# A change to a kernel

A Trainium2 kernel in Tile for eight cores. Each change is traced through the code before it is run; then its result is given, and at the end why.

## The inputs

From the reference program:

~~~python
D_MODEL = 1024
BATCH = 1
SEQ = 512
DEPTH = 1
HEAD_DIM = 64
ATT_Q_HEADS = 8
ATT_KV_HEADS = 2
ATT_GROUP = ATT_Q_HEADS // ATT_KV_HEADS
WINDOW = 128
ROPE_THETA = 10000.0
SGU_HEADS = 8
SGU_CHUNK = 128
ATT_WIDTH = ATT_Q_HEADS * HEAD_DIM
KV_WIDTH = ATT_KV_HEADS * HEAD_DIM
SGU_WIDTH = SGU_HEADS * HEAD_DIM
MIX_WIDTH = ATT_WIDTH + SGU_WIDTH
IN_COLS = ATT_WIDTH + 2 * KV_WIDTH + 2 * SGU_WIDTH
SPLITS = (ATT_WIDTH, ATT_WIDTH + KV_WIDTH, ATT_WIDTH + 2 * KV_WIDTH,
          ATT_WIDTH + 2 * KV_WIDTH + SGU_WIDTH)
PEER_HEADS = 8
PEER_N_KEYS = 128
PEER_N_EXPERTS = PEER_N_KEYS * PEER_N_KEYS
PEER_TOPK = 16
PEER_QDIM = 256
PEER_TOKEN_BLOCK = 128
EPS = 1e-6
kernel_name = "hybrid_sgu_swa_sink_peer_block"
_drawn_inputs = setup_float32
def setup_float32(seed: int = 0) -> dict:
    key = jax.random.key(0)
    ks = jax.random.split(key, 24)
    f32 = jnp.float32
    L, D = DEPTH, D_MODEL
    nrm = lambda k, shape, s: jax.random.normal(k, shape, f32) * s
    gain = lambda k, shape: 1.0 + 0.05 * jax.random.normal(k, shape, f32)
    return {
        "x": jax.random.normal(ks[0], (BATCH, SEQ, D), f32),
        "c": jax.random.normal(ks[1], (BATCH, D), f32),
        "w_ada": nrm(ks[2], (L, D, 6 * D), 0.5 * D ** -0.5),
        "b_ada": nrm(ks[3], (L, 6 * D), 0.02),
        "g_pre_mix": gain(ks[4], (L, D)),
        "g_post_mix": gain(ks[5], (L, D)),
        "g_pre_ffn": gain(ks[6], (L, D)),
        "g_post_ffn": gain(ks[7], (L, D)),
        "w_in": nrm(ks[8], (L, D, IN_COLS), D ** -0.5),
        "w_s": nrm(ks[9], (L, SGU_HEADS, SGU_CHUNK, SGU_CHUNK), SGU_CHUNK ** -0.5),
        "b_s": 1.0 + nrm(ks[10], (L, SGU_HEADS, SGU_CHUNK), 0.02),
        "sgu_ln_g": gain(ks[11], (L, SGU_HEADS, HEAD_DIM)),
        "sgu_ln_b": nrm(ks[12], (L, SGU_HEADS, HEAD_DIM), 0.02),
        "sinks": nrm(ks[13], (L, ATT_Q_HEADS), 0.5),
        "g_att_out": gain(ks[14], (L, ATT_WIDTH)),
        "g_sgu_out": gain(ks[15], (L, SGU_WIDTH)),
        "w_out": nrm(ks[16], (L, MIX_WIDTH, D), MIX_WIDTH ** -0.5),
        "w_query": nrm(ks[17], (L, D, PEER_HEADS * PEER_QDIM), D ** -0.5),
        "sub_keys": nrm(ks[18], (L, PEER_HEADS, 2, PEER_N_KEYS, PEER_QDIM // 2), (PEER_QDIM // 2) ** -0.5),
        "expert_down": nrm(ks[19], (L, PEER_N_EXPERTS, D), D ** -0.5),
        "expert_up": nrm(ks[20], (L, PEER_N_EXPERTS, D), PEER_HEADS ** -0.5),
    }
def setup_float32(seed=0):
    import zlib
    import numpy as np
    out = dict(_drawn_inputs(seed))
    spreads = {}
    factors = {'g_post_ffn': 4.131, 'b_s': 3.058, 'sgu_ln_b': 3.895, 'sinks': 7.413}
    for name, (base, spread) in spreads.items():
        noise = np.random.default_rng([zlib.crc32(name.encode()), seed]).standard_normal(out[name].shape)
        drawn = base * np.exp(spread * noise) if base else spread * noise
        out[name] = __import__('jax').numpy.asarray(drawn.astype(out[name].dtype))
    for name, factor in factors.items():
        out[name] = (out[name] * factor).astype(out[name].dtype)
    return out
def setup_inputs():
    return {k: jnp.asarray(v).astype(jnp.bfloat16) for k, v in setup_float32(0).items()}
~~~

## The kernel

This version passes the check below.

~~~python
import numpy as np
from contextlib import ExitStack
import concourse.bass as bass
from concourse import mybir
from concourse.kernels.custom_comms.mesh import tile_mesh_allgather_device, tile_mesh_alltoall_device
BF = mybir.dt.bfloat16
F32 = mybir.dt.float32
F16 = mybir.dt.float16
U32 = mybir.dt.uint32
ALU = mybir.AluOpType
AF = mybir.ActivationFunctionType
AX = mybir.AxisListType
ET = mybir.EngineType
GRP = [list(range(8))]
EPS = 1e-6
def input_shard_spec():
    e = ("core_a", "core_b", "hbm")
    return {
        "w_ada": (None, e, None),
        "c": (None, e),
        "w_s": (None, e, None, None),
        "b_s": (None, e, None),
        "sgu_ln_g": (None, e, None),
        "sgu_ln_b": (None, e, None),
        "sinks": (None, e),
        "expert_down": (None, e, None),
        "expert_up": (None, e, None),
    }
def _const_f32():
    inv = 10000.0 ** (-np.arange(32, dtype=np.float32) / 32)
    ang = np.arange(512, dtype=np.float32)[:, None] * inv[None, :].astype(np.float32)
    cs = np.stack([np.cos(ang), np.sin(ang)], 1).astype(np.float32)
    return cs.reshape(4, 128, 2, 32).transpose(1, 2, 0, 3).reshape(128, 256)
def _const_bf():
    ident = np.eye(128, dtype=np.float32)
    iota = np.broadcast_to(np.arange(128, dtype=np.float32), (128, 128))
    q = np.arange(128)[:, None]
    k = np.arange(256)[None, :] - 128
    diff = q - k
    valid = (diff >= 0) & (diff < 128)
    m1 = np.where(valid, 0.0, -1e30)
    m0 = np.where(valid & (k >= 0), 0.0, -1e30)
    triu = (np.arange(128)[:, None] <= np.arange(128)[None, :]).astype(np.float32)
    bones = np.zeros((128, 128), np.float32)
    bones[:64, :64] = 1.0 / 512
    bones[64:, 64:] = 1.0 / 512
    ones = np.full((128, 128), 1.0 / 1024, np.float32)
    sel = np.zeros((128, 16), np.float32)
    sel[np.arange(128), np.arange(128) % 16] = 1.0
    return np.concatenate([ident, iota, triu, bones, ones, sel, m0, m1], axis=1)
def kernel(tc, ins, outs):
    with tc.manual_schedule(engines={ET.PE, ET.Activation, ET.DVE, ET.SP}):
        _body(tc, ins, outs)
def _body(tc, ins, outs):
    import ml_dtypes
    nc = tc.nc
    V, S, P, T = nc.vector, nc.scalar, nc.gpsimd, nc.tensor
    SP = nc.sync
    cf_d = nc.inline_tensor(_const_f32(), name="cf_tab")
    cb_d = nc.inline_tensor(_const_bf().astype(ml_dtypes.bfloat16), name="cb_tab")
    e1d = nc.dram_tensor("e1d", [8, 64, 128], F32)
    NM2 = 11
    NW4 = 22
    with ExitStack() as ctx:
        cp = ctx.enter_context(tc.sbuf_pool(name="cp", bufs=1))
        wp = ctx.enter_context(tc.sbuf_pool(name="wp", bufs=1))
        pt = ctx.enter_context(tc.psum_pool(name="pt", bufs=2))
        pb = ctx.enter_context(tc.psum_pool(name="pb", bufs=2))
        mctx = ExitStack()
        pm = mctx.enter_context(tc.psum_pool(name="pm", bufs=1))
        def w4(shape, dt, name):
            return wp.tile(shape, dt, name=name, tag="w4", bufs=NW4)
        def m2(shape, dt, name):
            return wp.tile(shape, dt, name=name, tag="m2", bufs=NM2)
        def m1_(shape, dt, name):
            return wp.tile(shape, dt, name=name, tag="m1", bufs=7)
        def bank(shape, dt=F32, name="bk"):
            return pb.tile(shape, dt, name=name, tag="b")
        def tbank(shape, dt=F32, name="tk"):
            return pt.tile(shape, dt, name=name, tag="t")
        gtile = cp.tile([1, 16], F32, name="gtile")
        gate_n = [0]
        def gate(src):
            j = gate_n[0]
            gate_n[0] += 1
            SP.dma_start(out=gtile[0:1, j:j + 1], in_=src)
        pid = SP.partition_id()
        vpid = V.partition_id()
        NCB = 128 * 5 + 16 + 512
        rows = cp.tile([96, 128], BF, name="rows")
        cb = cp.tile([128, NCB], BF, name="cb")
        cf = cp.tile([128, 256], F32, name="cf")
        wadv = ins["w_ada"][0]
        cpt = cp.tile([128, 1], BF, name="cpt")
        S.dma_start(out=cpt[:], in_=ins["c"][0].unsqueeze(1))
        wada1 = w4([128, 2048], BF, "wada1")
        SP.dma_start(out=wada1[:], in_=wadv[:, 0:2048])
        SP.dma_start(out=cb[:], in_=cb_d[:])
        xv = ins["x"][0].rearrange("(b p) d -> p b d", p=128)
        xt = []
        for b2 in range(2):
            t = w4([128, 2, 1024], BF, f"x{b2}")
            S.dma_start(out=t[:], in_=xv[:, 2 * b2:2 * b2 + 2, :])
            xt += [t[:, 0], t[:, 1]]
        S.dma_start(out=rows[0:48, :], in_=ins["b_ada"][0].rearrange("(r c) -> r c", c=128))
        win = wp.tile([128, 8, 320], BF, name="win")
        wv = ins["w_in"][0].rearrange("(k p) c -> p k c", p=128)
        for j, b in enumerate((0, 512, 640, 768, 1280)):
            off = (pid // 4) * 64 + b if j in (1, 2) else pid * 64 + b
            SP.dma_start(out=win[:, :, j * 64:(j + 1) * 64], in_=wv[:, :, bass.ds(off, 64)])
        for i, nm in enumerate(("g_pre_mix", "g_post_mix", "g_pre_ffn", "g_post_ffn")):
            P.dma_start(out=rows[48 + 8 * i:56 + 8 * i, :], in_=ins[nm][0].rearrange("(r c) -> r c", c=128))
        P.dma_start(out=rows[80:88, 0:64], in_=ins["g_att_out"][0].rearrange("(r c) -> r c", c=64))
        P.dma_start(out=rows[80:88, 64:128], in_=ins["g_sgu_out"][0].rearrange("(r c) -> r c", c=64))
        SP.dma_start(out=cf[:], in_=cf_d[:])
        wsn = cp.tile([128, 128], BF, name="wsn")
        SP.dma_start(out=wsn[:], in_=ins["w_s"][0, 0])
        bs_b = cp.tile([128, 1], BF, name="bs_b")
        SP.dma_start(out=bs_b[:], in_=ins["b_s"][0, 0].unsqueeze(1))
        lng = cp.tile([128, 64], BF, name="lng")
        lnb = cp.tile([128, 64], BF, name="lnb")
        snk_b = cp.tile([128, 1], BF, name="snk_b")
        SP.dma_start(out=lng[:], in_=ins["sgu_ln_g"][0].to_broadcast([128, 64]))
        SP.dma_start(out=lnb[:], in_=ins["sgu_ln_b"][0].to_broadcast([128, 64]))
        SP.dma_start(out=snk_b[:], in_=ins["sinks"][:, :].to_broadcast([128, 1]))
        identb = cb[:, 0:128]
        iota = cb[:, 128:256]
        triu = cb[:, 256:384]
        bones = cb[:, 384:512]
        onesb = cb[:, 512:640]
        sel16 = cb[:, 640:656]
        mask0 = cb[:, 656:912]
        mask1 = cb[:, 912:1168]
        epst = cp.tile([128, 1], F32, name="epst")
        mh = cp.tile([128, 4], F32, name="mh")
        dm = cp.tile([128, 2], F32, name="dm")
        V.memset(epst[:], EPS)
        V.memset(mh[:], -0.5)
        V.memset(dm[:, 0:1], 1.0)
        def preload(func):
            S.activation(dm[:, 1:2], dm[:, 0:1], func)
        ce = cp.tile([128, 1], F32, name="ce")
        ca = cp.tile([128, 1], F32, name="ca")
        cc = cp.tile([128, 2], F16, name="cc")
        preload(AF.Exp)
        S.activation(ce[:], cpt[:], AF.Exp, scale=-1.0)
        preload(AF.Gelu)
        V.tensor_scalar(ce[:], ce[:], 1.0, None, op0=ALU.add)
        V.reciprocal(ce[:], ce[:])
        V.tensor_tensor(out=ca[:], in0=ce[:], in1=cpt[:], op=ALU.mult)
        V.tensor_copy(cc[:, 0:1], ca[:])
        V.tensor_tensor(out=cc[:, 1:2], in0=ca[:], in1=cc[:, 0:1], op=ALU.subtract)
        def ada(w, n, nm):
            pm_ = tbank([128, n, 2], name="pmod" + nm)
            for f in range(n):
                T.matmul(pm_[:, f, :], lhsT=w[f // 16][:, f % 16 * 128:(f % 16 + 1) * 128], rhs=cc[:], start=True, stop=True)
            mine = cp.tile([128, n], F32, name="mymod" + nm)
            V.tensor_reduce(mine[:], pm_[:], axis=AX.X, op=ALU.add)
            allm = cp.tile([128, 8, n], F32, name="modg" + nm)
            tile_mesh_allgather_device(tc, allm[:], mine[:], "R P F -> S P R F", replica_groups=GRP, stream="ada" + nm)
            return allm, mine
        modg1, mine1 = ada([wada1], 16, "1")
        gate(mine1[0:1, 0:1])
        edv = ins["expert_down"][0].rearrange("(i j) d -> j i d", j=128)
        ed_st = {}
        def ld_ed(i2):
            ed_st[i2] = w4([128, 2, 1024], BF, f"ed{i2}")
            for a in range(2):
                SP.dma_start(out=ed_st[i2][:, a, :], in_=edv[:, 2 * i2 + a, :])
        edT = {}
        fillq = list(range(16))
        def fill(n, eng):
            for _ in range(n):
                i = fillq.pop(0)
                if i % 2 == 0:
                    edT[i // 2] = w4([128, 2, 8, 128], BF, f"edT{i // 2}")
                p8 = tbank([128, 8, 128], BF, name=f"pe{i}")
                for k in range(8):
                    T.transpose(p8[:, k, :], ed_st[i // 2][:, i % 2, k * 128:(k + 1) * 128], identb)
                d = edT[i // 2][:, i % 2]
                if eng == "V":
                    V.tensor_copy(d, p8[:])
                else:
                    S.copy(d, p8[:])
        ld_ed(0)
        ld_ed(1)
        wada2 = []
        for q in range(2):
            t = w4([128, 2048], BF, f"wada2{q}")
            SP.dma_start(out=t[:], in_=wadv[:, 2048 + q * 2048:4096 + q * 2048])
            wada2.append(t)
        ld_ed(2)
        ld_ed(3)
        wo = []
        for h2_ in range(4):
            t = w4([128, 2, 1024], BF, f"wo{h2_}")
            for a in range(2):
                SP.dma_start(out=t[a * 64:(a + 1) * 64, :, :],
                             in_=ins["w_out"][0][a * 512 + h2_ * 128:a * 512 + h2_ * 128 + 128, :].rearrange("(h p) d -> p h d", p=64))
            wo.append(t)
        ld_ed(4)
        xT = []
        for half in range(2):
            xT.append(w4([128, 4, 512], BF, f"xT{half}"))
        ss = cp.tile([128, 4], F32, name="ss")
        identf = cp.tile([128, 128], F32, name="identf")
        identh = cp.tile([128, 128], F16, name="identh")
        ii = cp.tile([128, 64], F32, name="ii")
        P.tensor_copy(identh[:], identb)
        P.tensor_copy(identf[:], identb)
        P.tensor_tensor(out=ii[:], in0=identb[:, 0:64], in1=identb[:, 64:128], op=ALU.add)
        junk = m2([128, 1024], BF, "junk")
        for b in range(4):
            S.activation(junk[:], xt[b], AF.Square, accum_out=ss[:, b:b + 1])
            p8 = tbank([128, 8, 128], BF, name=f"px{b}")
            for k in range(8):
                T.transpose(p8[:, k, :], xt[b][:, k * 128:(k + 1) * 128], identb)
            V.tensor_copy(xT[0][:, :, b * 128:(b + 1) * 128], p8[:, 0:4, :])
            V.tensor_copy(xT[1][:, :, b * 128:(b + 1) * 128], p8[:, 4:8, :])
        ps = tbank([128, 88], BF, name="pv")
        T.transpose(ps[:], rows[0:88, :], identb[0:88, 0:88])
        vT = cp.tile([128, 88], F32, name="vT")
        V.tensor_copy(vT[:], ps[:])
        gpm, gqm, gpf, gqf, gout = (vT[:, 48 + 8 * i:56 + 8 * i] for i in range(5))
        msq = cp.tile([128, 4], F32, name="msq")
        r = cp.tile([128, 4], F32, name="r")
        V.tensor_scalar(msq[:], ss[:], 1.0 / 1024, EPS, op0=ALU.mult, op1=ALU.add)
        P.tensor_tensor(out=r[:], in0=msq[:], in1=mh[:], op=ALU.pow)
        ctr = cp.tile([128, 4, 32], F32, name="ctr")
        strr = cp.tile([128, 4, 32], F32, name="strr")
        P.tensor_tensor(out=ctr[:], in0=cf[:, 0:128].rearrange("p (b f) -> p b f", b=4), in1=r[:].unsqueeze(2).to_broadcast([128, 4, 32]), op=ALU.mult)
        P.tensor_tensor(out=strr[:], in0=cf[:, 128:256].rearrange("p (b f) -> p b f", b=4), in1=r[:].unsqueeze(2).to_broadcast([128, 4, 32]), op=ALU.mult)
        mod1 = cp.tile([128, 16], F32, name="mod1")
        V.tensor_reduce(mod1[:], modg1[:].rearrange("p r f -> p f r"), axis=AX.X, op=ALU.add)
        V.tensor_tensor(out=mod1[:], in0=mod1[:], in1=vT[:, 0:16], op=ALU.add)
        sh1, sc1 = mod1[:, 0:8], mod1[:, 8:16]
        a1 = cp.tile([128, 8], F32, name="a1")
        V.scalar_tensor_tensor(a1[:], sc1, 1.0, gpm, op0=ALU.add, op1=ALU.mult)
        wd = wp.tile([128, 8, 320], F16, name="wd")
        shh = cp.tile([128, 8, 2], F16, name="shh")
        for k in range(8):
            if k in (2, 5):
                S.activation(wd[:, k, :], win[:, k, :], AF.Copy, scale=a1[:, k:k + 1])
            else:
                V.tensor_scalar(wd[:, k, :], win[:, k, :], a1[:, k:k + 1], None, op0=ALU.mult)
        V.tensor_copy(shh[:], sh1.unsqueeze(2).to_broadcast([128, 8, 2]))
        rin = cp.tile([128, 4], F32, name="rin")
        rin2 = cp.tile([128, 4, 2], F16, name="rin2")
        V.tensor_tensor(out=rin[:], in0=msq[:], in1=r[:], op=ALU.mult)
        V.tensor_copy(rin2[:, :, 0], rin[:])
        V.tensor_tensor(out=rin2[:, :, 1], in0=rin[:], in1=rin2[:, :, 0], op=ALU.subtract)
        pp = pm.tile([128, 4, 512], F32, name="pp")
        def proj(k):
            for b in range(4):
                T.matmul(pp[:, b, 0:320], lhsT=xT[k // 4][:, k % 4, b * 128:(b + 1) * 128], rhs=wd[:, k, :], start=(k == 0), stop=False)
        for k in range(5):
            proj(k)
        pbias = bank([2, 320], name="pbias")
        for k in range(8):
            T.matmul(pbias[:], lhsT=shh[:, k, :], rhs=win[:, k, :], start=(k == 0), stop=(k == 7))
        prr = bank([2, 4, 128], F16, name="prr")
        for b in range(4):
            T.transpose(prr[:, b, :], rin2[:, b, :], identh[:])
        bias2 = cp.tile([2, 320], F16, name="bias2")
        S.copy(bias2[:], pbias[:])
        rrow = cp.tile([2, 4, 128], F16, name="rrow")
        V.tensor_copy(rrow[:], prr[:])
        for k in range(5, 8):
            proj(k)
        for b in range(4):
            T.matmul(pp[:, b, 0:320], lhsT=rrow[:, b, :], rhs=bias2[:], start=False, stop=True)
        t1 = m2([128, 4, 4, 32], F32, "t1")
        t2 = m2([128, 4, 4, 32], F32, "t2")
        qk16 = m1_([128, 4, 128], F16, "qk16")
        def cw_(t, n):
            return t[:].unsqueeze(2).to_broadcast([128, 4, n, 32])
        pq4 = pp[:, :, 0:128].rearrange("p b (g f) -> p b g f", f=32)
        pqa = pp[:, :, 0:128].rearrange("p b (h a f) -> p b h a f", h=2, a=2)
        t1a = t1[:].rearrange("p b (h a) f -> p b h a f", h=2)
        t2a = t2[:].rearrange("p b (h a) f -> p b h a f", h=2)
        qka = qk16[:].rearrange("p b (h a f) -> p b h a f", h=2, a=2)
        V.tensor_tensor(out=t1[:], in0=pq4, in1=cw_(ctr, 4), op=ALU.mult)
        V.tensor_tensor(out=t2[:], in0=pq4, in1=cw_(strr, 4), op=ALU.mult)
        V.tensor_tensor(out=qka[:, :, :, 0, :], in0=t1a[:, :, :, 0, :], in1=t2a[:, :, :, 1, :], op=ALU.subtract)
        V.tensor_tensor(out=qka[:, :, :, 1, :], in0=t1a[:, :, :, 1, :], in1=t2a[:, :, :, 0, :], op=ALU.add)
        uv = m2([128, 4, 128], F32, "uv")
        v16 = m1_([128, 4, 64], F16, "v16")
        for b in range(4):
            S.activation(uv[:, b, :], pp[:, b, 192:320], AF.Gelu, scale=r[:, b:b + 1])
        for b in range(4):
            S.activation(v16[:, b, :], pp[:, b, 128:192], AF.Copy, scale=r[:, b:b + 1])
        preload(AF.Exp)
        p1 = tbank([128, 128], BF, name="pws")
        T.transpose(p1[:], wsn[:], identb)
        fill(1, "S")
        pqk = bank([64, 2, 4, 128], F16, name="pqk")
        for a in range(2):
            for b in range(4):
                T.transpose(pqk[:, a, b, :], qk16[:, b, a * 64:(a + 1) * 64], identh[:])
        qT = m1_([64, 4, 128], F16, "qT")
        kT = wp.tile([64, 5, 128], F16, name="kT")
        P.memset(kT[:, 0, :], 0.0)
        S.activation(qT[:], pqk[:, 0], AF.Copy, scale=0.125)
        V.tensor_copy(kT[:, 1:5, :], pqk[:, 1])
        mv = cp.tile([128, 4, 2], F32, name="mv")
        bst = cp.tile([128, 4, 6], F32, name="bst")
        for b in range(4):
            V.bn_stats(bst[:, b, :], uv[:, b, 64:128])
        for b in range(4):
            V.bn_aggr(mv[:, b, :], bst[:, b, :])
        snk = cp.tile([128, 1], F32, name="snk")
        V.tensor_copy(snk[:], snk_b[:])
        rs = cp.tile([128, 4], F32, name="rs")
        P.tensor_scalar(rs[:], mv[:, :, 1], EPS, None, op0=ALU.add)
        P.tensor_tensor(out=rs[:], in0=rs[:], in1=mh[:], op=ALU.pow)
        vn = m1_([128, 4, 64], F32, "vn")
        vn16 = m1_([128, 4, 64], F16, "vn16")
        P.tensor_tensor(out=vn[:], in0=uv[:, :, 64:128], in1=mv[:, :, 0:1].to_broadcast([128, 4, 64]), op=ALU.subtract)
        P.tensor_tensor(out=vn[:], in0=vn[:], in1=rs[:].unsqueeze(2).to_broadcast([128, 4, 64]), op=ALU.mult)
        P.tensor_tensor(out=vn[:], in0=vn[:], in1=lng[:].unsqueeze(1).to_broadcast([128, 4, 64]), op=ALU.mult)
        P.tensor_tensor(out=vn16[:], in0=vn[:], in1=lnb[:].unsqueeze(1).to_broadcast([128, 4, 64]), op=ALU.add)
        p16 = m2([128, 4, 256], F16, "p16")
        den = cp.tile([128, 4], F32, name="den")
        negm = cp.tile([128, 4], F32, name="negm")
        mx = cp.tile([128, 4], F32, name="mx")
        psc = []
        for pr in range(2):
            t = bank([128, 2, 256], name=f"psc{pr}")
            psc.append(t)
            for a in range(2):
                b = pr * 2 + a
                T.matmul(t[:, a, :], lhsT=identb, rhs=(mask0 if b == 0 else mask1), start=True, stop=False)
                T.matmul(t[:, a, :], lhsT=qT[:, b, :], rhs=kT[:, b:b + 2, :].rearrange("p a b -> p (a b)"), start=False, stop=True)
        for pr in range(2):
            V.tensor_reduce(mx[:, 2 * pr:2 * pr + 2], psc[pr][:], axis=AX.X, op=ALU.max)
            V.tensor_scalar(negm[:, 2 * pr:2 * pr + 2], mx[:, 2 * pr:2 * pr + 2], snk[:], -1.0, op0=ALU.max, op1=ALU.mult)
            for a in range(2):
                b = pr * 2 + a
                S.activation(p16[:, b, :], psc[pr][:, a, :], AF.Exp, bias=negm[:, b:b + 1], accum_out=den[:, b:b + 1])
        sk_e = cp.tile([128, 4], F32, name="sk_e")
        S.activation(sk_e[:], negm[:], AF.Exp, bias=snk[:])
        bs = cp.tile([128, 1], F32, name="bs")
        V.tensor_copy(bs[:], bs_b[:])
        wsT = cp.tile([128, 128], BF, name="wsT")
        V.tensor_tensor(out=wsT[:], in0=p1[:], in1=triu, op=ALU.mult)
        fill(3, "V")
        rden = cp.tile([128, 4], F32, name="rden")
        ppt = bank([128, 8, 128], F16, name="ppt")
        for b in range(4):
            for a in range(2):
                if b == 0 and a == 0:
                    continue
                T.transpose(ppt[:, 2 * b + a, :], p16[:, b, a * 128:(a + 1) * 128], identh[:])
        pT = m2([128, 8, 128], F16, "pT")
        V.tensor_copy(pT[:, 1:4, :], ppt[:, 1:4, :])
        S.copy(pT[:, 4:8, :], ppt[:, 4:8, :])
        V.tensor_tensor(out=rden[:], in0=den[:], in1=sk_e[:], op=ALU.add)
        V.reciprocal(rden[:], rden[:])
        pmx = tbank([128, 4, 64], name="pmx")
        T.matmul(pmx[:].rearrange("p a b -> p (a b)"), lhsT=wsT[:], rhs=vn16[:].rearrange("p a b -> p (a b)"), start=True, stop=True)
        patt = bank([128, 4, 64], name="patt")
        for b in range(4):
            T.matmul(patt[:, b, :], lhsT=pT[:, 2 * b + 1, :], rhs=v16[:, b, :], start=True, stop=(b == 0))
            if b:
                T.matmul(patt[:, b, :], lhsT=pT[:, 2 * b, :], rhs=v16[:, b - 1, :], start=False, stop=True)
        as_ = m2([128, 4, 128], F32, "as_")
        V.scalar_tensor_tensor(as_[:, :, 64:128], pmx[:], bs[:], uv[:, :, 0:64], op0=ALU.add, op1=ALU.mult)
        V.tensor_tensor(out=as_[:, :, 0:64], in0=patt[:], in1=rden[:].unsqueeze(2).to_broadcast([128, 4, 64]), op=ALU.mult)
        modg2, mine2 = ada(wada2, 32, "2")
        pas = bank([128, 4, 128], name="pas")
        for b in range(4):
            T.transpose(pas[:, b, :], as_[:, b, :], identf[:])
        ysend = m2([128, 8, 64], F32, "ysend")
        S.copy(ysend[:].rearrange("p s (b t) -> p s b t", b=4), pas[:].rearrange("p b (s t) -> p s b t", s=8))
        preload(AF.Sqrt)
        yT = m2([128, 8, 64], F32, "yT")
        tile_mesh_alltoall_device(tc, yT[:], ysend[:], replica_groups=GRP, stream="mix")
        mctx.close()
        pc = ctx.enter_context(tc.psum_pool(name="pc", bufs=4))
        def cbank(shape, dt=F32, name="bk"):
            return pc.tile(shape, dt, name=name, tag="c")
        gate(yT[0:1, 0, 0:1])
        wq = []
        wqv = ins["w_query"][0].rearrange("(k p) c -> p k c", p=128)
        def ld_wq(k):
            t = w4([128, 2048], BF, f"wq{k}")
            for a in range(2):
                SP.dma_start(out=t[:, a * 1024:(a + 1) * 1024], in_=wqv[:, k, a * 1024:(a + 1) * 1024])
            wq.append(t)
        ld_ed(5)
        ld_ed(6)
        ld_ed(7)
        ld_wq(0)
        ld_wq(1)
        sk = w4([128, 16, 128], BF, "sk")
        SP.dma_start(out=sk[:], in_=ins["sub_keys"][0].rearrange("h p n d -> (h p n) d").rearrange("(q r) d -> q r d", r=16))
        def bc(v, w=64):
            return v.unsqueeze(2).to_broadcast([128, 8, w])
        def norm_sq(src, name, w=64):
            sq = wp.tile([128, 8, w], BF, name="sq" + name, tag="sq", bufs=2)
            S.activation(sq[:], src, AF.Square)
            return sq
        def norm_sum(sq, ones_l, name, w=64):
            pss = tbank([128, w], name="pss" + name)
            for k in range(8):
                T.matmul(pss[:], lhsT=ones_l, rhs=sq[:, k, :], start=(k == 0), stop=(k == 7))
            rt = cp.tile([128, w], F32, name="rt" + name)
            S.activation(rt[:], pss[:], AF.Sqrt, bias=epst[:])
            V.reciprocal(rt[:], rt[:])
            return rt[:].unsqueeze(1).to_broadcast([128, 8, w])
        fill(2, "V")
        fill(2, "S")
        mod2 = cp.tile([128, 32], F32, name="mod2")
        V.tensor_reduce(mod2[:], modg2[:].rearrange("p r f -> p f r"), axis=AX.X, op=ALU.add)
        V.tensor_tensor(out=mod2[:], in0=mod2[:], in1=vT[:, 16:48], op=ALU.add)
        gt1, sh2, sc2, gt2 = (mod2[:, 8 * i:8 * i + 8] for i in range(4))
        a2 = cp.tile([128, 8], F32, name="a2")
        V.scalar_tensor_tensor(a2[:], sc2, 1.0, gpf, op0=ALU.add, op1=ALU.mult)
        gg1 = cp.tile([128, 8], F32, name="gg1")
        V.tensor_tensor(out=gg1[:], in0=gt1, in1=gqm, op=ALU.mult)
        gg2 = cp.tile([128, 8], F32, name="gg2")
        V.tensor_tensor(out=gg2[:], in0=gt2, in1=gqf, op=ALU.mult)
        xoT = cp.tile([128, 8, 64], F32, name="xoT")
        for half in range(2):
            V.tensor_copy(xoT[:, half * 4:half * 4 + 4, :].rearrange("p k (b t) -> p k b t", b=4),
                          xT[half][:].rearrange("p k (b q) -> p k b q", b=4)[:, :, :, bass.ds(vpid * 16, 16)])
        sq = norm_sq(yT[:], "y")
        yg = m2([128, 8, 64], F32, "yg")
        V.tensor_tensor(out=yg[:], in0=yT[:], in1=bc(gout), op=ALU.mult)
        rr = norm_sum(sq, bones, "y")
        yh = m1_([128, 8, 64], F16, "yh")
        V.tensor_tensor(out=yh[:], in0=yg[:], in1=rr, op=ALU.mult)
        fill(1, "S")
        pw = cbank([128, 8, 64], name="pw")
        for dc in range(8):
            for h in range(8):
                T.matmul(pw[:, dc, :], lhsT=wo[h // 2][:, h % 2, dc * 128:(dc + 1) * 128], rhs=yh[:, h, :], start=(h == 0), stop=(h == 7))
        sq = norm_sq(pw[:], "w")
        y1 = m2([128, 8, 64], F32, "y1")
        V.tensor_tensor(out=y1[:], in0=pw[:], in1=bc(gg1[:]), op=ALU.mult)
        rr = norm_sum(sq, onesb, "w")
        fill(1, "S")
        V.tensor_tensor(out=y1[:], in0=y1[:], in1=rr, op=ALU.mult)
        x1 = m2([128, 8, 64], F32, "x1")
        V.tensor_tensor(out=x1[:], in0=y1[:], in1=xoT[:], op=ALU.add)
        sq = norm_sq(x1[:], "x")
        h2 = m2([128, 8, 64], F32, "h2")
        V.tensor_tensor(out=h2[:], in0=x1[:], in1=bc(a2[:]), op=ALU.mult)
        rr = norm_sum(sq, onesb, "x")
        V.tensor_tensor(out=h2[:], in0=h2[:], in1=rr, op=ALU.mult)
        h2h = m1_([128, 8, 64], F16, "h2h")
        h2l = m1_([128, 8, 64], F16, "h2l")
        V.tensor_tensor(out=h2h[:], in0=h2[:], in1=bc(sh2), op=ALU.add)
        h2a = wp.tile([128, 8, 512], F16, name="h2a")
        tile_mesh_allgather_device(tc, h2a[:], h2h[:].rearrange("p a b -> p (a b)"), "R P F -> S P R F", replica_groups=GRP, stream="h2")
        V.tensor_tensor(out=h2[:], in0=h2[:], in1=bc(sh2), op=ALU.add)
        V.tensor_tensor(out=h2l[:], in0=h2[:], in1=h2h[:], op=ALU.subtract)
        preload(AF.Gelu)
        for k in range(2, 8):
            ld_wq(k)
        fill(len(fillq), "S")
        skT = wp.tile([128, 16, 128], BF, name="skT")
        for g in range(2):
            p8 = tbank([128, 8, 128], BF, name=f"psk{g}")
            for k in range(8):
                T.transpose(p8[:, k, :], sk[:, g * 8 + k, :], identb)
            S.copy(skT[:].rearrange("p h (a r) -> p r (h a)", r=16)[:, g * 8:(g + 1) * 8, :], p8[:])
        pq = [bank([128, 8, 64], name=f"pq{g}") for g in range(2)]
        def qk_(k):
            for part in (h2h, h2l):
                for hp in range(16):
                    T.matmul(pq[hp // 8][:, hp % 8, :], lhsT=wq[k][:, hp * 128:(hp + 1) * 128], rhs=part[:, k, :],
                             start=(k == 0 and part is h2h and hp % 8 == 0), stop=(k == 7 and part is h2l and hp % 8 == 7))
        AT = wp.tile([128, 16, 512], BF, name="AT")
        def expA(i):
            pa = cbank([128, 512], name=f"pa{i}")
            for k in range(8):
                T.matmul(pa[:].rearrange("p (r t) -> p r t", r=8), lhsT=edT[i // 2][:, i % 2, k, :], rhs=h2a[:, :, k * 64:(k + 1) * 64], start=(k == 0), stop=(k == 7))
            S.activation(AT[:, i, :], pa[:], AF.Gelu)
        for k in range(5):
            qk_(k)
        expA(0)
        expA(1)
        for k in range(5, 8):
            qk_(k)
        qh = m2([128, 16, 64], F16, "qh")
        ql = m2([128, 16, 64], F16, "ql")
        sS = wp.tile([128, 4, 2, 128], F32, name="sS")
        for g in range(2):
            V.tensor_copy(qh[:, g * 8:(g + 1) * 8, :], pq[g][:])
            V.tensor_tensor(out=ql[:, g * 8:(g + 1) * 8, :], in0=pq[g][:], in1=qh[:, g * 8:(g + 1) * 8, :], op=ALU.subtract)
        expA(2)
        for g in range(2):
            pS = tbank([128, 2, 2, 128], name=f"pS{g}")
            for tl in range(2):
                for hh in range(2):
                    h = 2 * (2 * g + tl) + hh
                    for p in range(2):
                        T.matmul(pS[hh * 64:(hh + 1) * 64, tl, p, :], lhsT=qh[:, 2 * h + p, :], rhs=skT[:, 2 * h + p, :], start=True, stop=False)
                        T.matmul(pS[hh * 64:(hh + 1) * 64, tl, p, :], lhsT=ql[:, 2 * h + p, :], rhs=skT[:, 2 * h + p, :], start=False, stop=True)
            V.tensor_copy(sS[:, 2 * g:2 * g + 2], pS[:])
        eu = []
        euv = ins["expert_up"][0].rearrange("(i j) d -> j i d", j=128)
        def ld_eu(i2):
            t = w4([128, 2, 1024], BF, f"eu{i2}")
            SP.dma_start(out=t[:], in_=euv[:, 2 * i2:2 * i2 + 2, :])
            eu.append(t)
        m0 = cp.tile([128, 4, 16], F32, name="m0")
        m1 = cp.tile([128, 4, 16], F32, name="m1")
        ix = cp.tile([128, 4, 16], U32, name="ix")
        nm1 = cp.tile([128, 4], F32, name="nm1")
        s2 = m2([128, 4, 128], F32, "s2")
        e1s = m2([128, 4, 128], F32, "e1s")
        for tl in range(4):
            V.max(m1[:, tl, 0:8], sS[:, tl, 1, :])
        V.tensor_scalar(nm1[:], m1[:, :, 0], -1.0, None, op0=ALU.mult)
        for tl in range(4):
            S.activation(e1s[:, tl, :], sS[:, tl, 1, :], AF.Exp, bias=nm1[:, tl:tl + 1])
        ld_eu(0)
        ld_eu(1)
        for hh in range(2):
            SP.dma_start(out=e1d[hh * 4:hh * 4 + 4].rearrange("l t n -> t l n"), in_=e1s[hh * 64:hh * 64 + 64])
        ld_eu(2)
        ld_eu(3)
        e1b = {}
        def ld_e1b(c):
            e1b[c] = wp.tile([128, 16, 128], F32, name=f"e1b{c}", tag="e1b", bufs=2)
            SP.dma_start(out=e1b[c][:], in_=e1d[:, c * 16:c * 16 + 16, :].rearrange("a t n -> a (t n)").unsqueeze(1).to_broadcast([8, 16, 2048]))
        ld_e1b(0)
        ld_eu(4)
        ld_e1b(1)
        for i2 in range(5, 8):
            ld_eu(i2)
        for tl in range(4):
            V.match_replace(s2[:, tl, :], m1[:, tl, 0:8], sS[:, tl, 1, :], -1e30)
            V.max(m1[:, tl, 8:16], s2[:, tl, :])
        for i in range(3, 8):
            expA(i)
        for tl in range(4):
            V.max(m0[:, tl, 0:8], sS[:, tl, 0, :])
        for tl in range(4):
            V.match_replace(s2[:, tl, :], m0[:, tl, 0:8], sS[:, tl, 0, :], -1e30)
        for tl in range(4):
            V.max(m0[:, tl, 8:16], s2[:, tl, :])
        for tl in range(4):
            V.max_index(ix[:, tl, 0:8], m0[:, tl, 0:8], sS[:, tl, 0, :])
        for tl in range(4):
            V.max_index(ix[:, tl, 8:16], m0[:, tl, 8:16], s2[:, tl, :])
        m0s = cp.tile([128, 4, 16], F32, name="m0s")
        m1s = cp.tile([128, 4, 16], F32, name="m1s")
        V.tensor_tensor(out=m0s[:], in0=m0[:], in1=m0[:, :, 0:1].to_broadcast([128, 4, 16]), op=ALU.subtract)
        V.tensor_tensor(out=m1s[:], in0=m1[:], in1=m1[:, :, 0:1].to_broadcast([128, 4, 16]), op=ALU.subtract)
        cand = cp.tile([128, 4, 54], F32, name="cand")
        off = 0
        for a, b, n in ((0, 1, 16), (1, 2, 8), (2, 4, 5), (4, 8, 3), (8, 16, 1)):
            sz = (b - a) * n
            V.tensor_tensor(out=cand[:, :, off:off + sz].rearrange("p t (a n) -> p t a n", n=n),
                            in0=m0s[:, :, a:b].unsqueeze(3).to_broadcast([128, 4, b - a, n]),
                            in1=m1s[:, :, 0:n].unsqueeze(2).to_broadcast([128, 4, b - a, n]), op=ALU.add)
            off += sz
        ctop = cp.tile([128, 4, 24], F32, name="ctop")
        cw = cp.tile([128, 4, 54], F32, name="cw")
        for tl in range(4):
            V.max(ctop[:, tl, 0:8], cand[:, tl, :])
        for tl in range(4):
            V.match_replace(cw[:, tl, :], ctop[:, tl, 0:8], cand[:, tl, :], -1e30)
        for tl in range(4):
            V.max(ctop[:, tl, 8:16], cw[:, tl, :])
        for tl in range(4):
            V.match_replace(cw[:, tl, :], ctop[:, tl, 8:16], cw[:, tl, :], -1e30)
        for tl in range(4):
            V.max(ctop[:, tl, 16:24], cw[:, tl, :])
        q3 = cp.tile([128, 3, 4, 16], F32, name="q3")
        pre = cp.tile([128, 3, 4, 16], F32, name="pre")
        mid = cp.tile([128, 4], F32, name="mid")
        V.tensor_tensor(out=mid[:], in0=ctop[:, :, 15], in1=ctop[:, :, 16], op=ALU.add)
        V.tensor_copy(pre[:, 1], ctop[:, :, 0:16])
        V.scalar_tensor_tensor(pre[:, 0], mid[:].unsqueeze(2).to_broadcast([128, 4, 16]), 0.5, m0s[:], op0=ALU.mult, op1=ALU.subtract)
        V.tensor_copy(pre[:, 2], m0s[:])
        V.scalar_tensor_tensor(pre[:, 0], m1s[:, :, 15:16].to_broadcast([128, 4, 16]), 1.0 + 1e-5, pre[:, 0], op0=ALU.mult, op1=ALU.max)
        V.tensor_copy(q3[:, 2], ix[:])
        ex = cp.tile([128, 3, 4, 16], F32, name="ex")
        S.activation(ex[:], pre[:], AF.Exp)
        preload(AF.Gelu)
        zz = cp.tile([128, 4], F32, name="zz")
        V.tensor_reduce(zz[:], ex[:, 1], axis=AX.X, op=ALU.add)
        V.tensor_copy(q3[:, 0], ex[:, 0])
        V.reciprocal(zz[:], zz[:])
        V.tensor_tensor(out=q3[:, 1], in0=ex[:, 2], in1=zz[:].unsqueeze(2).to_broadcast([128, 4, 16]), op=ALU.mult)
        for i in range(8, 10):
            expA(i)
        ptk = tbank([128, 3, 64], name="ptk")
        for a in range(3):
            for hh in range(2):
                q = slice(hh * 64, hh * 64 + 64)
                T.matmul(ptk[q, a, :], lhsT=q3[q, a].rearrange("p t k -> p (t k)"), rhs=ii[q, :], start=True, stop=True)
        tk = cp.tile([128, 3, 64], F32, name="tkT")
        V.tensor_copy(tk[:], ptk[:])
        Rt, oht, grt = {}, {}, {}
        def gate_ops(c):
            Rt[c] = w4([128, 16, 128], BF, f"R{c}")
            oht[c] = w4([128, 16, 128], BF, f"oh{c}")
            for t in range(16):
                tt = c * 16 + t
                V.scalar_tensor_tensor(Rt[c][:, t, :], e1b[c][:, t, :], tk[:, 0, tt:tt + 1], e1b[c][:, t, :], op0=ALU.is_ge, op1=ALU.mult)
                (P if t % 4 == 3 else V).tensor_scalar(oht[c][:, t, :], iota, tk[:, 2, tt:tt + 1], tk[:, 1, tt:tt + 1], op0=ALU.is_equal, op1=ALU.mult)
        def gate_mm(c):
            gs = w4([128, 8, 16, 16], BF, f"gs{c}")
            for q4 in range(4):
                pg = bank([128, 4, 128], name=f"pg{c}{q4}")
                for t in range(4):
                    T.matmul(pg[:, t, :], lhsT=Rt[c][:, q4 * 4 + t, :], rhs=oht[c][:, q4 * 4 + t, :], start=True, stop=True)
                S.copy(gs[:].rearrange("p s i t -> p (s i) t")[:, :, q4 * 4:q4 * 4 + 4], pg[:].rearrange("p t i -> p i t"))
            grt[c] = w4([128, 8, 16, 16], BF, f"gr{c}")
            tile_mesh_alltoall_device(tc, grt[c][:].rearrange("p s i t -> p s (i t)"), gs[:].rearrange("p s i t -> p s (i t)"), replica_groups=GRP, stream=f"g{c % 2}")
        gat, yrt, y2t, obt, rrt, sqt, pzt, oat = {}, {}, {}, {}, {}, {}, {}, {}
        def ga_op(c):
            gat[c] = w4([128, 16, 8, 16], BF, f"ga{c}")
            V.tensor_tensor(out=gat[c][:], in0=grt[c][:].rearrange("p r i t -> p i r t"),
                            in1=AT[:].rearrange("p i (r t) -> p i r t", r=8)[:, :, :, c * 16:(c + 1) * 16], op=ALU.mult)
        def experts(c, hooks):
            py = [cbank([128, 512], name=f"py{c}{hf}") for hf in range(2)]
            for i in range(16):
                for hf in range(2):
                    T.matmul(py[hf][:], lhsT=gat[c][:, i].rearrange("p r t -> p (r t)"), rhs=eu[i // 2][:, i % 2, hf * 512:(hf + 1) * 512],
                             start=(i == 0), stop=(i == 15))
                if i in hooks:
                    hooks[i]()
            yb = m2([128, 1024], BF, f"yb{c}")
            S.copy(yb[:, 0:512], py[0][:])
            V.tensor_copy(yb[:, 512:1024], py[1][:])
            yrt[c] = m2([128, 1024], BF, f"yr{c}")
            tile_mesh_alltoall_device(tc, yrt[c][:], yb[:], "R (S t) d -> S (R t) d", replica_groups=GRP, stream=f"y{c % 2}")
        def fin1(c):
            pz = tbank([128, 8, 16], name=f"pz{c}")
            pzt[c] = pz
            for dc in range(8):
                T.matmul(pz[:, dc, :], lhsT=yrt[c][:, dc * 128:(dc + 1) * 128], rhs=sel16, start=True, stop=True)
            sqt[c] = norm_sq(pz[:], f"f{c}", 16)
            y2t[c] = wp.tile([128, 8, 16], F32, name=f"y2{c}", tag="y2", bufs=2)
            V.tensor_tensor(out=y2t[c][:], in0=pz[:], in1=bc(gg2[:], 16), op=ALU.mult)
        def fin2(c):
            rr = norm_sum(sqt[c], onesb, f"f{c}", 16)
            V.tensor_tensor(out=y2t[c][:], in0=y2t[c][:], in1=rr, op=ALU.mult)
            ob = wp.tile([128, 8, 16], BF, name=f"ob{c}", tag="ob", bufs=2)
            V.tensor_tensor(out=ob[:], in0=y2t[c][:], in1=x1[:, :, c * 16:(c + 1) * 16], op=ALU.add)
            oat[c] = m2([128, 8, 8, 16], BF, f"oa{c}")
            tile_mesh_allgather_device(tc, oat[c][:], ob[:], "R P K T -> S P K R T", replica_groups=GRP, stream=f"o{c % 2}")
        def fin3(c):
            osb = m2([128, 1024], BF, f"osb{c}")
            po = tbank([128, 8, 128], BF, name=f"po{c}")
            for k in range(8):
                T.transpose(po[:, k, :], oat[c][:, k].rearrange("p r t -> p (r t)"), identb)
            V.tensor_copy(osb[:], po[:].rearrange("p a b -> p (a b)"))
            SP.dma_start(out=outs[0][0, c * 128:(c + 1) * 128, :], in_=osb[:])
        gate_ops(0)
        for i in range(10, 15):
            expA(i)
        gate_mm(0)
        gate_ops(1)
        ld_e1b(2)
        expA(15)
        preload(AF.Sqrt)
        gate_mm(1)
        ga_op(0)
        experts(0, {})
        ld_e1b(3)
        gate_ops(2)
        gate_mm(2)
        ga_op(1)
        gate_ops(3)
        experts(1, {6: lambda: fin1(0), 10: lambda: fin2(0)})
        gate_mm(3)
        ga_op(2)
        experts(2, {2: lambda: fin3(0), 6: lambda: fin1(1), 10: lambda: fin2(1)})
        ga_op(3)
        experts(3, {2: lambda: fin3(1), 6: lambda: fin1(2), 10: lambda: fin2(2)})
        fin3(2)
        fin1(3)
        fin2(3)
        fin3(3)
~~~

## The check

Each version is built for the chip and then run in the instruction-level simulator with its race detector on. The run must end, and the outputs must be finite and agree with the reference within bounds. A version can fail by a data race, a semaphore race, a deadlock, NaN or inf, wrong values, a read of memory that it has not written, or a refusal by the build. The simulator fills memory that was never written with NaN and refuses most reads of bytes that still belong to an earlier tile. Tile gives a tile its slot at its first write; tiles of one tag take their slots in the order in which the code first writes them, while other ready work may be reordered; a deadlock over slots is found when the kernel is built.

## Change 1, to the kernel above

~~~diff
--- before.py
+++ after.py
@@ -59,8 +59,8 @@
     cf_d = nc.inline_tensor(_const_f32(), name="cf_tab")
     cb_d = nc.inline_tensor(_const_bf().astype(ml_dtypes.bfloat16), name="cb_tab")
     e1d = nc.dram_tensor("e1d", [8, 64, 128], F32)
-    NM2 = 11
-    NW4 = 22
+    NM2 = 10
+    NW4 = 24
     with ExitStack() as ctx:
         cp = ctx.enter_context(tc.sbuf_pool(name="cp", bufs=1))
         wp = ctx.enter_context(tc.sbuf_pool(name="wp", bufs=1))
@@ -92,10 +92,10 @@
         cf = cp.tile([128, 256], F32, name="cf")
         wadv = ins["w_ada"][0]
         cpt = cp.tile([128, 1], BF, name="cpt")
+        wada1 = w4([128, 2048], BF, "wada1")
+        S.dma_start(out=wada1[:], in_=wadv[:, 0:2048])
         S.dma_start(out=cpt[:], in_=ins["c"][0].unsqueeze(1))
-        wada1 = w4([128, 2048], BF, "wada1")
-        SP.dma_start(out=wada1[:], in_=wadv[:, 0:2048])
-        SP.dma_start(out=cb[:], in_=cb_d[:])
+        S.dma_start(out=cb[:, 0:656], in_=cb_d[:, 0:656])
         xv = ins["x"][0].rearrange("(b p) d -> p b d", p=128)
         xt = []
         for b2 in range(2):
@@ -113,6 +113,7 @@
         P.dma_start(out=rows[80:88, 0:64], in_=ins["g_att_out"][0].rearrange("(r c) -> r c", c=64))
         P.dma_start(out=rows[80:88, 64:128], in_=ins["g_sgu_out"][0].rearrange("(r c) -> r c", c=64))
         SP.dma_start(out=cf[:], in_=cf_d[:])
+        SP.dma_start(out=cb[:, 656:1168], in_=cb_d[:, 656:1168])
         wsn = cp.tile([128, 128], BF, name="wsn")
         SP.dma_start(out=wsn[:], in_=ins["w_s"][0, 0])
         bs_b = cp.tile([128, 1], BF, name="bs_b")
@@ -139,6 +140,12 @@
         V.memset(dm[:, 0:1], 1.0)
         def preload(func):
             S.activation(dm[:, 1:2], dm[:, 0:1], func)
+        wz = cp.tile([128, 512], BF, name="wz")
+        V.memset(wz[:], 0.0)
+        def warm(n):
+            t = bank([128, 512], name="warm")
+            for _ in range(n):
+                T.matmul(t[:], lhsT=wz[:, 0:128], rhs=wz[:], start=True, stop=True)
         ce = cp.tile([128, 1], F32, name="ce")
         ca = cp.tile([128, 1], F32, name="ca")
         cc = cp.tile([128, 2], F16, name="cc")
@@ -159,7 +166,9 @@
             allm = cp.tile([128, 8, n], F32, name="modg" + nm)
             tile_mesh_allgather_device(tc, allm[:], mine[:], "R P F -> S P R F", replica_groups=GRP, stream="ada" + nm)
             return allm, mine
+        warm(4)
         modg1, mine1 = ada([wada1], 16, "1")
+        warm(3)
         gate(mine1[0:1, 0:1])
         edv = ins["expert_down"][0].rearrange("(i j) d -> j i d", j=128)
         ed_st = {}
@@ -199,6 +208,8 @@
                              in_=ins["w_out"][0][a * 512 + h2_ * 128:a * 512 + h2_ * 128 + 128, :].rearrange("(h p) d -> p h d", p=64))
             wo.append(t)
         ld_ed(4)
+        ld_ed(5)
+        ld_ed(6)
         xT = []
         for half in range(2):
             xT.append(w4([128, 4, 512], BF, f"xT{half}"))
@@ -253,6 +264,7 @@
         def proj(k):
             for b in range(4):
                 T.matmul(pp[:, b, 0:320], lhsT=xT[k // 4][:, k % 4, b * 128:(b + 1) * 128], rhs=wd[:, k, :], start=(k == 0), stop=False)
+        warm(2)
         for k in range(5):
             proj(k)
         pbias = bank([2, 320], name="pbias")
@@ -287,21 +299,21 @@
         v16 = m1_([128, 4, 64], F16, "v16")
         for b in range(4):
             S.activation(uv[:, b, :], pp[:, b, 192:320], AF.Gelu, scale=r[:, b:b + 1])
-        for b in range(4):
-            S.activation(v16[:, b, :], pp[:, b, 128:192], AF.Copy, scale=r[:, b:b + 1])
-        preload(AF.Exp)
         p1 = tbank([128, 128], BF, name="pws")
         T.transpose(p1[:], wsn[:], identb)
-        fill(1, "S")
-        pqk = bank([64, 2, 4, 128], F16, name="pqk")
+        modg2, mine2 = ada(wada2, 32, "2")
+        pqk = [bank([64, 4, 128], F16, name=f"pqk{a}") for a in range(2)]
         for a in range(2):
             for b in range(4):
-                T.transpose(pqk[:, a, b, :], qk16[:, b, a * 64:(a + 1) * 64], identh[:])
+                T.transpose(pqk[a][:, b, :], qk16[:, b, a * 64:(a + 1) * 64], identh[:])
         qT = m1_([64, 4, 128], F16, "qT")
         kT = wp.tile([64, 5, 128], F16, name="kT")
         P.memset(kT[:, 0, :], 0.0)
-        S.activation(qT[:], pqk[:, 0], AF.Copy, scale=0.125)
-        V.tensor_copy(kT[:, 1:5, :], pqk[:, 1])
+        S.activation(qT[:], pqk[0][:], AF.Copy, scale=0.125)
+        V.tensor_copy(kT[:, 1:5, :], pqk[1][:])
+        for b in range(4):
+            S.activation(v16[:, b, :], pp[:, b, 128:192], AF.Copy, scale=r[:, b:b + 1])
+        preload(AF.Exp)
         mv = cp.tile([128, 4, 2], F32, name="mv")
         bst = cp.tile([128, 4, 6], F32, name="bst")
         for b in range(4):
@@ -345,15 +357,15 @@
         V.tensor_tensor(out=wsT[:], in0=p1[:], in1=triu, op=ALU.mult)
         fill(3, "V")
         rden = cp.tile([128, 4], F32, name="rden")
-        ppt = bank([128, 8, 128], F16, name="ppt")
+        ppt = [bank([128, 4, 128], F16, name=f"ppt{a}") for a in range(2)]
         for b in range(4):
             for a in range(2):
                 if b == 0 and a == 0:
                     continue
-                T.transpose(ppt[:, 2 * b + a, :], p16[:, b, a * 128:(a + 1) * 128], identh[:])
+                T.transpose(ppt[b // 2][:, b % 2 * 2 + a, :], p16[:, b, a * 128:(a + 1) * 128], identh[:])
         pT = m2([128, 8, 128], F16, "pT")
-        V.tensor_copy(pT[:, 1:4, :], ppt[:, 1:4, :])
-        S.copy(pT[:, 4:8, :], ppt[:, 4:8, :])
+        V.tensor_copy(pT[:, 1:4, :], ppt[0][:, 1:4, :])
+        S.copy(pT[:, 4:8, :], ppt[1][:])
         V.tensor_tensor(out=rden[:], in0=den[:], in1=sk_e[:], op=ALU.add)
         V.reciprocal(rden[:], rden[:])
         pmx = tbank([128, 4, 64], name="pmx")
@@ -366,7 +378,6 @@
         as_ = m2([128, 4, 128], F32, "as_")
         V.scalar_tensor_tensor(as_[:, :, 64:128], pmx[:], bs[:], uv[:, :, 0:64], op0=ALU.add, op1=ALU.mult)
         V.tensor_tensor(out=as_[:, :, 0:64], in0=patt[:], in1=rden[:].unsqueeze(2).to_broadcast([128, 4, 64]), op=ALU.mult)
-        modg2, mine2 = ada(wada2, 32, "2")
         pas = bank([128, 4, 128], name="pas")
         for b in range(4):
             T.transpose(pas[:, b, :], as_[:, b, :], identf[:])
@@ -379,7 +390,7 @@
         pc = ctx.enter_context(tc.psum_pool(name="pc", bufs=4))
         def cbank(shape, dt=F32, name="bk"):
             return pc.tile(shape, dt, name=name, tag="c")
-        gate(yT[0:1, 0, 0:1])
+        gate(ysend[0:1, 0, 0:1])
         wq = []
         wqv = ins["w_query"][0].rearrange("(k p) c -> p k c", p=128)
         def ld_wq(k):
@@ -387,13 +398,9 @@
             for a in range(2):
                 SP.dma_start(out=t[:, a * 1024:(a + 1) * 1024], in_=wqv[:, k, a * 1024:(a + 1) * 1024])
             wq.append(t)
-        ld_ed(5)
-        ld_ed(6)
         ld_ed(7)
-        ld_wq(0)
-        ld_wq(1)
-        sk = w4([128, 16, 128], BF, "sk")
-        SP.dma_start(out=sk[:], in_=ins["sub_keys"][0].rearrange("h p n d -> (h p n) d").rearrange("(q r) d -> q r d", r=16))
+        for k in range(6):
+            ld_wq(k)
         def bc(v, w=64):
             return v.unsqueeze(2).to_broadcast([128, 8, w])
         def norm_sq(src, name, w=64):
@@ -408,8 +415,7 @@
             S.activation(rt[:], pss[:], AF.Sqrt, bias=epst[:])
             V.reciprocal(rt[:], rt[:])
             return rt[:].unsqueeze(1).to_broadcast([128, 8, w])
-        fill(2, "V")
-        fill(2, "S")
+        fill(3, "V")
         mod2 = cp.tile([128, 32], F32, name="mod2")
         V.tensor_reduce(mod2[:], modg2[:].rearrange("p r f -> p f r"), axis=AX.X, op=ALU.add)
         V.tensor_tensor(out=mod2[:], in0=mod2[:], in1=vT[:, 16:48], op=ALU.add)
@@ -430,7 +436,7 @@
         rr = norm_sum(sq, bones, "y")
         yh = m1_([128, 8, 64], F16, "yh")
         V.tensor_tensor(out=yh[:], in0=yg[:], in1=rr, op=ALU.mult)
-        fill(1, "S")
+        fill(2, "S")
         pw = cbank([128, 8, 64], name="pw")
         for dc in range(8):
             for h in range(8):
@@ -439,7 +445,7 @@
         y1 = m2([128, 8, 64], F32, "y1")
         V.tensor_tensor(out=y1[:], in0=pw[:], in1=bc(gg1[:]), op=ALU.mult)
         rr = norm_sum(sq, onesb, "w")
-        fill(1, "S")
+        fill(3, "S")
         V.tensor_tensor(out=y1[:], in0=y1[:], in1=rr, op=ALU.mult)
         x1 = m2([128, 8, 64], F32, "x1")
         V.tensor_tensor(out=x1[:], in0=y1[:], in1=xoT[:], op=ALU.add)
@@ -447,6 +453,7 @@
         h2 = m2([128, 8, 64], F32, "h2")
         V.tensor_tensor(out=h2[:], in0=x1[:], in1=bc(a2[:]), op=ALU.mult)
         rr = norm_sum(sq, onesb, "x")
+        fill(2, "S")
         V.tensor_tensor(out=h2[:], in0=h2[:], in1=rr, op=ALU.mult)
         h2h = m1_([128, 8, 64], F16, "h2h")
         h2l = m1_([128, 8, 64], F16, "h2l")
@@ -456,15 +463,11 @@
         V.tensor_tensor(out=h2[:], in0=h2[:], in1=bc(sh2), op=ALU.add)
         V.tensor_tensor(out=h2l[:], in0=h2[:], in1=h2h[:], op=ALU.subtract)
         preload(AF.Gelu)
-        for k in range(2, 8):
+        gate(h2h[0:1, 0, 0:2].bitcast(F32))
+        for k in range(6, 8):
             ld_wq(k)
-        fill(len(fillq), "S")
-        skT = wp.tile([128, 16, 128], BF, name="skT")
-        for g in range(2):
-            p8 = tbank([128, 8, 128], BF, name=f"psk{g}")
-            for k in range(8):
-                T.transpose(p8[:, k, :], sk[:, g * 8 + k, :], identb)
-            S.copy(skT[:].rearrange("p h (a r) -> p r (h a)", r=16)[:, g * 8:(g + 1) * 8, :], p8[:])
+        sk = w4([128, 16, 128], BF, "sk")
+        SP.dma_start(out=sk[:], in_=ins["sub_keys"][0].rearrange("h p n d -> (h p n) d").rearrange("(q r) d -> q r d", r=16))
         pq = [bank([128, 8, 64], name=f"pq{g}") for g in range(2)]
         def qk_(k):
             for part in (h2h, h2l):
@@ -477,18 +480,25 @@
             for k in range(8):
                 T.matmul(pa[:].rearrange("p (r t) -> p r t", r=8), lhsT=edT[i // 2][:, i % 2, k, :], rhs=h2a[:, :, k * 64:(k + 1) * 64], start=(k == 0), stop=(k == 7))
             S.activation(AT[:, i, :], pa[:], AF.Gelu)
-        for k in range(5):
+        for k in range(6):
             qk_(k)
         expA(0)
-        expA(1)
-        for k in range(5, 8):
+        for k in range(6, 8):
             qk_(k)
+        fill(len(fillq), "V")
+        skT = wp.tile([128, 16, 128], BF, name="skT")
+        for g in range(2):
+            p8 = tbank([128, 8, 128], BF, name=f"psk{g}")
+            for k in range(8):
+                T.transpose(p8[:, k, :], sk[:, g * 8 + k, :], identb)
+            S.copy(skT[:].rearrange("p h (a r) -> p r (h a)", r=16)[:, g * 8:(g + 1) * 8, :], p8[:])
         qh = m2([128, 16, 64], F16, "qh")
         ql = m2([128, 16, 64], F16, "ql")
         sS = wp.tile([128, 4, 2, 128], F32, name="sS")
         for g in range(2):
             V.tensor_copy(qh[:, g * 8:(g + 1) * 8, :], pq[g][:])
             V.tensor_tensor(out=ql[:, g * 8:(g + 1) * 8, :], in0=pq[g][:], in1=qh[:, g * 8:(g + 1) * 8, :], op=ALU.subtract)
+        expA(1)
         expA(2)
         for g in range(2):
             pS = tbank([128, 2, 2, 128], name=f"pS{g}")
@@ -663,9 +673,9 @@
         preload(AF.Sqrt)
         gate_mm(1)
         ga_op(0)
-        experts(0, {})
         ld_e1b(3)
         gate_ops(2)
+        experts(0, {})
         gate_mm(2)
         ga_op(1)
         gate_ops(3)
~~~

### Trace

1. Hunks in order.
 - `NM2` 11→10 and `NW4` 22→24: ring sizes of tags m2 and w4.
 - `wada1` moves to the S queue. `cb` is loaded in two pieces, columns 0:656 (S) and 656:1168 (SP).
 - New `wz` (cp, 1024 B) and `warm(n)` on tag b, called with 4, 3 and 2.
 - `ld_ed(5)` and `ld_ed(6)` move ahead of the `xT` writes.
 - `ada(wada2...)` moves before `pqk`. `pqk` becomes two tag-b banks. The `v16` copies and `preload(AF.Exp)` come later, and `fill(1,"S")` goes.
 - `ppt` becomes two banks.
 - The gate reads `ysend` in place of `yT`. `wq0..5` load early. A new gate reads `h2h` through a bitcast. `sk` loads later.
 - Fills are redistributed; the `skT` build moves after `qk_`; `expA(1)` moves.
 - `gate_ops(2)` and `ld_e1b(3)` precede `experts(0)`.

2. Space: does two more w4 slots fit? Bytes per partition, small tiles rounded to 32.
 - wp: w4 24·4096 = 98304; m2 10·2048 = 20480; m1 7·1024 = 7168; win and wd 10240; kT 1280; sq 2048; skT 4096; h2a 8192; AT 16384; sS 4096; e1b 2·8192 = 16384; y2 1024; ob 512. Sum 190208.
 - cp: gtile, rows, cb, cf 3680; cpt, wsn, bs_b, lng, lnb, snk_b 608; epst to cc 192; wz 1024; mymod and modg 1728; ss 32; identities and ii 1024; vT 352; msq, r 64; ctr, strr 1024; mod1 to rin2 192; bias2, rrow 1664; mv, bst, snk, rs 192; den, negm, mx, sk_e, bs 160; wsT, rden 288; rt tiles 1024; mod2, a2, gg1, gg2 224; xoT 2048; m0, m1, ix, nm1, m0s, m1s 1312; cand, ctop, cw 2112; q3, pre, mid, ex, zz, tk 3136. Sum 22080.
 - Total 212288. The Trainium skill's page "SBUF — State Buffer" gives 224 KiB less 16 KiB of scratch, about 208 KiB. It fits by about 500 bytes. Any SBUF the mesh helpers take for themselves is left out of the printed code.

3. First loads. `S.dma_start(out=wada1[:]...)` precedes the `cpt` load; neither waits on the other. The two `cb` pieces meet at column 656, and 656+512 = 1168 = NCB. `sel16` ends at 656 and `mask0` starts there, so every column has a writer and no slice straddles two writers wrongly. Closed.

4. `warm`: who writes `wz`? `V.memset(wz[:], 0.0)` is emitted before the first call. Output [128,512] F32 is exactly one bank, the moving operand is 512 wide, and each matmul has `start=True`. Nothing reads the tile, so its release rests on the PE alone. `warm(2)` needs a free tag-b bank: only the earlier warm tiles used b. Its `first_mm` clears its own bank, not the four `pp` banks in pm. Closed.

5. PSUM count: pt 2 + pb 2 + pm 4 = 8, unchanged. Tag b order: warm ×3, pbias, prr, pqk0, pqk1, psc0, psc1, ppt0, ppt1, patt, pas, pq0, pq1, then the sixteen pg. Can a pair of two-bank users lock up? pqk0 follows `S.copy(bias2...)`, pqk1 follows `V.tensor_copy(rrow...)`; both precede on their queues. psc0 waits for the qT activation and psc1 for the kT copy. ppt0 and ppt1 wait for reductions and Exps already queued. patt waits for the V read of ppt0, pas for the S read of ppt1. No reader sits behind the writer it frees. Closed.

6. Tag t: `p1` stays unread until `wsT`, while `pmod2` takes the second slot. `V.tensor_reduce(mine...)` frees pmod2 before the kT copy. Then pe0 takes that slot, and pe1 waits for `wsT`. That V instruction waits on p1 and triu, and the V work ahead of it needs psc, whose matmuls precede the fill on PE. No cycle.

7. Index check. `ppt[b // 2][:, b % 2 * 2 + a, :]`: b=0,a=1 goes to ppt0[1]; b=1 to ppt0[2,3]; b=2 to ppt1[0,1]; b=3 to ppt1[2,3]. `pT[:, 1:4]` reads ppt0[1:4] and `pT[:, 4:8]` reads all of ppt1. Old index 2b+a is preserved, and ppt0[0] is unwritten but unread. pqk[0] feeds qT and pqk[1] feeds kT, as the halves did. `v16` is written later but still before `patt`, and `pp` lives until `mctx.close()`.

8. w4 in first-write order: wada1 1, x 2–3, ed0–1 4–5, wada2 6–7, ed2–3 8–9, wo 10–13, ed4–6 14–16, xT 17–18, edT0–1 19–20, ed7 21, wq0–5 22–27, edT2 28, edT3 29, edT4–5 30–31, edT6 32, wq6–7 33–34, sk 35, edT7 36, eu 37–44.
 - wq5 (27) needs three releases: wada1, x0, x1, all used before `ysend`.
 - edT2 (28) needs four: the wada2 pair is free after the moved ada.
 - edT6 (32) needs eight: five so far plus ed0–ed4 gives ten.
 - sk (35) needs eleven: ed5 makes eleven, and wo and xT have also been read by then.
 - eu7 (44) needs twenty: seventeen, plus ed6, ed7, eight wq and sk gives 28. `expA` keeps only edT0–7 live.
 No wait points forward.

9. Fill count: 3+3+2+3+2 = 13, leaving i=13,14,15 for `fill(len(fillq), "V")`. These need ed6 and ed7, both loaded. `expA(0..2)` reads edT0 and edT1, filled at i=0..3. The last edT is written before `expA(14)`. Closed.

10. Does SP hang on the new gates? `gate(ysend...)` waits on `S.copy(ysend...)`, which needs nothing queued later on SP. `gate(h2h...)` waits on V, whose chain needs wo, edT slots and yT, not wq6 or sk. `qk_(6)` then waits for loads behind that gate, while h2h is already written. `expA(0)` between needs h2a, sent from h2h. No cycle.
 The bitcast takes two F16 elements, 4 bytes from the start of a tile, into one F32 element, matching `gtile[0:1, j:j+1]`: no DMA cast, so the SP queue is legal. A finite F16 upper half cannot make an all-ones F32 exponent. Only three gate columns of 16 are used.

11. m1: eight tiles over seven slots; qT is now written before v16. h2l needs one release, qk16's, read by the pqk transposes. m2 with ten slots: junk, t1, t2, uv, p16, pT, as_, ysend, yT, yg fill ten, and y1 takes junk's or t1's. Later only x1 stays long, beside a few of yb, yr, oa, osb. Closed.

12. `sk` reaches `skT` before pS reads it: the transposes are emitted before the pS loop. The pq banks stay held until qh and ql, while fill and psk use tag t, so neither blocks the other. The pq `start` flags remain on the first matmul in each bank, and the interleaved `expA(0)` uses pc.

13. Tail: `ld_e1b(3)` needs e1b1, last read by `gate_ops(1)`; e1b2 took e1b0's slot. `gate_ops(2)` on V needs e1b2, tk and two w4 slots, free after edT0–7 and R0, oh0. None depends on `experts(0)`. The matmuls of `experts(0)` need ga0, already emitted on V.

14. Weighing: no certain fault. The riskiest place is space, closed by the sum 212288 against about 208 KiB; next is the w4 order, closed at sk, where eleven releases are needed and seventeen have been made. The ada2 exchange has its own stream and dedicated cp tiles, though the helper's body is left out. Forecast: the version passes.

Verdict before the run: it passes the check (chance of passing: 77 in 100).

### Result

The version passed the check.

## Why change 1 passed

A near version read memory that it had not written, or went out of bounds:

~~~text
concourse.bass_interp.WorkerFailure: Worker process crashed during simulation: 1 (exit code 1), 2 (exit code 1), 3 (exit code 1), 4 (exit code 1), 5 (exit code 1), 6 (exit code 1), 7 (exit code 1), 8 (exit code 1)
Worker 1 raised RuntimeError: Attempt to read data for sbuf tensor AT_885 (id: 125) accessed memory that's partially uninitialized
(The other workers' errors are in this exception's `raised`, and on stderr.)
~~~

From that version to this one:

~~~diff
--- before.py
+++ after.py
@@ -499,4 +499,5 @@
             V.tensor_copy(qh[:, g * 8:(g + 1) * 8, :], pq[g][:])
             V.tensor_tensor(out=ql[:, g * 8:(g + 1) * 8, :], in0=pq[g][:], in1=qh[:, g * 8:(g + 1) * 8, :], op=ALU.subtract)
+        expA(1)
         expA(2)
         for g in range(2):
~~~

The place where the near version breaks is the coverage of `AT`. `ga_op` reads `AT[:].rearrange("p i (r t) -> p i r t", r=8)[:, :, :, c * 16:(c + 1) * 16]`, so every one of the 16 values of `i` must be written first, each by its own `S.activation(AT[:, i, :], pa[:], AF.Gelu)`.

The change takes `expA(1)` out of its place after `expA(0)` and puts it back before `expA(2)`. The calls are then 0, 1, 2, `range(3, 8)`, `range(8, 10)`, `range(10, 15)` and 15: sixteen, each once, all emitted before `ga_op(0)`. The moved call has its operands: `edT[0][:, 1]` is written by the fill of i=1, and `h2a` by the allgather before it.

The near version differs only by lacking that `expA(1)`. Row 1 of `AT`, 512 bf16 values or 1024 bytes per partition, then has no writer, and the message reports that a read of `AT_885` met partially uninitialized memory. The message names no reading instruction; the multiply of `ga_op(0)` is the likely one, since it is the first read of `AT`.

The deciding rule, that never-written memory may as a rule not be read, comes from the stated check and the message. What a chip would hold in those bytes was not run.

The trace in hindsight. No single step decided it: steps 2 to 13 closed space, slots, banks and queue order. The space sum recounts to 190208 + 22080 = 212288, about 500 below the limit of about 208 KiB, and the w4 needs of 3, 4, 8, 11 and 20 releases recount too.

The trace did not count the writers of `AT`. Step 1 says only "`expA(1)` moves", step 9 checks the operands of "`expA(0..2)`", and step 13 looks at `ga0` without asking who wrote all 16 rows of `AT`. That is the risk the near run exposes.

Steps 2 and 14 left the mesh helpers' own SBUF and body open as unprinted; the pass settles that they fit and order correctly in the simulator, nothing about the chip.

To carry over. When a change moves one call out of a hand-unrolled series that fills a shared tile, list every index written across all remaining calls and compare it with the first read of the whole tile.
